# A change to a kernel

A Trainium2 kernel in Tile for eight cores. Each change is traced through the code before it is run; then its result is given, and at the end why.

## The inputs

From the reference program:

~~~python
D_MODEL = 2048
BATCH = 1
SEQ = 256
DEPTH = 2
ALPHA = (2.0 * DEPTH) ** 0.25
BETA = (8.0 * DEPTH) ** -0.25
LN_EPS = 1e-5
HEAD_DIM = 64
N_HEADS = D_MODEL // HEAD_DIM
N_KV = N_HEADS // 8
GROUP = N_HEADS // N_KV
WINDOW = 128
BLOCK = 128
QKV_DIM = (N_HEADS + 2 * N_KV) * HEAD_DIM
POOL_WINDOWS = (2, 4, 8, 16)
N_POOL_GROUPS = len(POOL_WINDOWS)
POOL_GC = D_MODEL // N_POOL_GROUPS
N_KEYS = 128
N_EXPERTS = N_KEYS * N_KEYS
PEER_HEADS = 8
PEER_TOPK = 16
PEER_DK = 128
PEER_CHUNK = 128
N_ATTN_LAYERS = (DEPTH + 1) // 2
N_POOL_LAYERS = DEPTH // 2
kernel_name = "hybrid_swa_pool_peer_deepnorm"
_drawn_inputs = setup_float32
def setup_float32(seed: int = 0) -> dict:
    key = jax.random.key(0)
    ks = jax.random.split(key, 14)
    f32 = jnp.float32
    x = jax.random.normal(ks[0], (BATCH, SEQ, D_MODEL), f32)
    w_qkv = jax.random.normal(ks[1], (N_ATTN_LAYERS, D_MODEL, QKV_DIM), f32) * D_MODEL ** -0.5
    col_scale = jnp.concatenate([jnp.ones(((N_HEADS + N_KV) * HEAD_DIM,), f32),
                                 jnp.full((N_KV * HEAD_DIM,), BETA, f32)])
    w_qkv = w_qkv * col_scale
    w_o = jax.random.normal(ks[2], (N_ATTN_LAYERS, N_HEADS * HEAD_DIM, D_MODEL), f32) * (
        (N_HEADS * HEAD_DIM) ** -0.5 * BETA)
    sinks = jax.random.normal(ks[3], (N_ATTN_LAYERS, N_HEADS), f32) * 0.5
    pool_w = jax.random.normal(ks[4], (N_POOL_LAYERS, N_POOL_GROUPS, POOL_GC, POOL_GC), f32) * (
        POOL_GC ** -0.5 * BETA)
    pool_scale = 1.0 + 0.02 * jax.random.normal(ks[5], (N_POOL_LAYERS, D_MODEL), f32)
    ln_gain = 1.0 + 0.02 * jax.random.normal(ks[6], (DEPTH, 2, D_MODEL), f32)
    ln_bias = 0.02 * jax.random.normal(ks[7], (DEPTH, 2, D_MODEL), f32)
    peer_w_query = jax.random.normal(ks[8], (DEPTH, D_MODEL, PEER_HEADS * 2 * PEER_DK), f32) * D_MODEL ** -0.5
    peer_sub_keys = jax.random.normal(ks[9], (DEPTH, PEER_HEADS, 2, N_KEYS, PEER_DK), f32) * PEER_DK ** -0.5
    peer_u = jax.random.normal(ks[10], (DEPTH, N_EXPERTS, D_MODEL), f32) * D_MODEL ** -0.5
    peer_v = jax.random.normal(ks[11], (DEPTH, N_EXPERTS, D_MODEL), f32) * (PEER_HEADS ** -0.5 * BETA)
    return {"x": x, "attn_w_qkv": w_qkv, "attn_w_o": w_o, "attn_sinks": sinks,
            "pool_w": pool_w, "pool_scale": pool_scale, "ln_gain": ln_gain, "ln_bias": ln_bias,
            "peer_w_query": peer_w_query, "peer_sub_keys": peer_sub_keys,
            "peer_u": peer_u, "peer_v": peer_v}
def setup_float32(seed=0):
    import zlib
    import numpy as np
    out = dict(_drawn_inputs(seed))
    spreads = {}
    factors = {'attn_sinks': 6.853, 'pool_scale': 18.957}
    for name, (base, spread) in spreads.items():
        noise = np.random.default_rng([zlib.crc32(name.encode()), seed]).standard_normal(out[name].shape)
        drawn = base * np.exp(spread * noise) if base else spread * noise
        out[name] = __import__('jax').numpy.asarray(drawn.astype(out[name].dtype))
    for name, factor in factors.items():
        out[name] = (out[name] * factor).astype(out[name].dtype)
    return out
def setup_inputs():
    return {k: jnp.asarray(v).astype(jnp.bfloat16) for k, v in setup_float32(0).items()}
~~~

## The kernel

This version passes the check below. Parts that the changes do not touch are left out, as marked.

~~~python
import numpy as np
import concourse.bass as bass
from concourse import mybir
from concourse.masks import make_identity
from concourse.kernels.custom_comms.mesh import (
    tile_mesh_allgather_device,
    tile_mesh_alltoall_device,
    tile_mesh_reducescatter_device,
)
BF = mybir.dt.bfloat16
F32 = mybir.dt.float32
U32 = mybir.dt.uint32
AF = mybir.ActivationFunctionType
OP = mybir.AluOpType
AX = mybir.AxisListType
CORES = ("core_a", "core_b", "hbm")
RG = [list(range(8))]
ALPHA = float((2.0 * 2) ** 0.25)
EPS = 1e-5
NEG = -3.0e38
def input_shard_spec():
    return {
        "attn_w_o": (None, CORES, None),
        "peer_w_query": (None, None, CORES),
        "peer_sub_keys": (None, CORES, None, None, None),
        "peer_u": (None, CORES, None),
        "peer_v": (None, CORES, None),
    }
def _slope_table():
    slopes = np.array([2.0 ** (-8.0 * (h + 1) / 32) for h in range(32)], np.float32)
    return np.stack([-slopes[4 * c:4 * c + 4].reshape(2, 2).T.reshape(4) for c in range(8)])
# ... lines 32 to 46 left out
def kernel(tc, ins, outs):
# ... lines 48 to 62 left out
    def bounded(v, lo, hi):
        return nc.s_assert_within(v, lo, hi, skip_runtime_bounds_check_because="partition_id is in range(8)")
# ... lines 65 to 70 left out
    ):
        def bank(pool, shape, dt=F32, tag="b"):
            return pool.tile(shape, dt, name="ps", tag=tag)
        loads = []
        DEPTH = 16384
        def dep(d, ins):
            tc.add_manual_dep(d.ins, ins.name,
                              mybir.DependencyInfo(mybir.DependencyClass.Sync, mybir.DependencyReason.DATA),
                              reason="keep the DMA queues short for the exchanges")
        def ld(out, in_, small=False, size=4096, after=()):
            d = nc.sync.dma_start(out=out, in_=in_)
            for a in after:
                dep(d, a.ins)
            if small:
                return d
            total = (loads[-1][1] if loads else 0) + size
            old = [x for x, t in loads if t <= total - DEPTH]
            if old:
                dep(d, old[-1])
            loads.append((d.ins, total))
            return d
        ident = per.tile([128, 128], BF, name="ident")
        make_identity(nc, ident[:])
        iotaT = per.tile([128, 128, 4], BF, name="iotaT")
        iotaR = per.tile([128, 128], BF, name="iotaR")
        mhalf = per.tile([128, 1], F32, name="mhalf")
        nc.vector.memset(mhalf[:], -0.5)
        res = [per.tile([128, 256], F32, name=f"res{h}") for h in range(2)]
        gb = {}
        blk = per.tile([128, 128], F32, name="blk")
        bt = per.tile([128, 3, 128], BF, name="bt")
        rc = per.tile([128, 2], F32, name="rc")
        pick = per.tile([128, 240], BF, name="pick")
        psc = per.tile([128, 256], BF, name="psc")
        pw = per.tile([128, 4, 256], BF, name="pw")
        UT = [[per.tile([128, 8, 512, 2], BF, name=f"ut{l}_{j}", tag=f"ut{j}") for j in range(4)]
              for l in range(2)]
        raws = {}
        def load_u(l, ch, between=(), halves=None, after=()):
            if halves:
                hv = [t[:].rearrange("q (e f) -> q e f", f=512) for t in halves]
            else:
# ... lines 113 to 115 left out
                else:
                    raw = per.tile([128, 8, 512], BF, name="raw", tag="raw", bufs=2)[:]
# ... lines 118 to 130 left out
        def flip_u(l, ch, parts=(0, 2)):
            dst = UT[l][ch // 2][:].bitcast(F32).rearrange("q c e o -> q c (e o)")
            n = 4 if parts == (0, 2) else 2
            for qt in parts:
                o = 256 * (ch % 2) + 64 * qt
                e = 2 * (qt % 2)
                rf = raws[l, ch][qt // 2].bitcast(F32)
                nc.vector.transpose(
                    dst[:, :, o:o + 32 * n].rearrange("q c (e j) -> q e c j", j=32),
                    rf[:, e:e + n, :].rearrange("q e (c i) -> q e c i", i=32),
                )
        def fq(l, ch, *parts):
            return lambda: flip_u(l, ch, parts or (0, 2))
        def load_wq(l):
            wq = per.tile([128, 8, 2, 256], BF, name="wq", tag="wq")
            src = ins["peer_w_query"][l].rearrange("(b c i p) n -> b i c p n", b=4, c=8, i=32, p=2)
            for b in range(4):
                ld(out=wq[32 * b:32 * b + 32], in_=src[b])
            kn = per.tile([128, 2, 128], BF, name="kn", tag="kn")
            ld(out=kn[:], in_=ins["peer_sub_keys"][l, 0].rearrange("p n k -> n p k"))
            return wq, kn
        def flip_keys(kn):
            pt = bank(pm, [128, 2, 128], BF)
            for p in range(2):
                nc.tensor.transpose(pt[:, p, :], kn[:, p, :], ident[:])
            kT = per.tile([128, 2, 128], BF, name="keysT", tag="keysT")
            nc.vector.tensor_copy(kT[:], pt[:])
            return kT
        def load_gb(i, j):
            g = per.tile([128, 256], BF, name=f"g{i}{j}", tag=f"g{j}")
            b = per.tile([128, 256], BF, name=f"b{i}{j}", tag=f"b{j}")
            for dst, nm in ((g, "ln_gain"), (b, "ln_bias")):
                ld(
                    out=dst[:],
                    in_=ins[nm][i, j].rearrange("(dc f) -> dc f", f=256).unsqueeze(1).broadcast_to([8, 16, 256]),
                    small=True,
                )
            gb[i, j] = (g, b)
        def ln_steps(red_, half, i, j, fin, want_f32=True, on_pool=False):
            box = {}
            def fill(fills):
                for f in fills:
                    f()
            def s1():
                red = red_() if callable(red_) else red_
                z = box["z"] = per.tile([128, 256], F32, name="z", tag="z")
                st = box["st"] = per.tile([128, 6], F32, name="st", tag="st", bufs=2)
                sq = box["sq"] = per.tile([128, 256], F32, name="sq", tag="sq")
# ... lines 179 to 188 left out
            def mm():
                st = box["st"]
                ps = box["ps"] = bank(pm, [128, 2])
                nc.tensor.matmul(ps[:, 0:1], blk[:], st[:, 0:1], start=True, stop=True)
                nc.tensor.matmul(ps[:, 1:2], blk[:], st[:, 1:2], start=True, stop=True)
            def s2(*fills):
# ... lines 195 to 203 left out
                if on_pool:
                    xb = per.tile([128, 256], BF, name="xb", tag="xb", bufs=2)
# ... lines 206 to 214 left out
                xb = per.tile([128, 256], BF, name="xb", tag="xb", bufs=2)
# ... lines 216 to 223 left out
        class Sends:
            def __init__(self, stream=None, **outs):
                self.outs = outs
                self.left = list(outs)
                self.cm = tc.collective(replica_groups=RG, shared_outs=[o[1] for o in outs.values()],
                                        sems=len(outs), stream=stream)
                self.cc = self.cm.__enter__()
                self.sems = dict(zip(outs, self.cc.sems))
            def send(self, name, in_, **kw):
                tile, ap = self.outs[name]
                inc = self.cc.remote_dma_broadcast_einops(ap, in_, remote_sem=self.sems[name], **kw)
                self.cc.wait_inc(self.sems[name], inc, acquire=[ap])
                self.left.remove(name)
                if not self.left:
                    self.cm.__exit__(None, None, None)
                return tile
        def xT_tile():
            xT = per.tile([128, 8, 4, 2, 16, 2], BF, name="xT", tag="x4", bufs=3)
            return xT, xT[:].rearrange("q r k d t p -> q r (k d t p)")
        def xn_tile():
            xn = per.tile([128, 8, 256], BF, name="xn", tag="x4", bufs=3)
            return xn, xn[:]
        def parts_tile():
            parts = per.tile([128, 8, 256], BF, name="parts", tag="x4", bufs=3)
            return parts, parts[:]
        def pr_tile():
            pr = per.tile([128, 3, 16], BF, name="pr", tag="pr", bufs=2)
            return pr, pr[:]
        def G_tile():
            G = per.tile([128, 8, 16, 16], BF, name="G", tag="G")
            return G, G[:].rearrange("q r n t -> q r (n t)")
        def yr_tile(tag="red", bufs=1):
            yr = per.tile([128, 256], BF, name="yr", tag=tag, bufs=bufs)
            return yr, yr[:]
        grp_of = {}
        def gather_T(xb, key):
            xl = per.tile([128, 4, 2, 16, 2], BF, name="xl", tag="xl", bufs=2)
            nc.vector.transpose(
                xl[:].bitcast(F32).rearrange("q k d t o -> q (k d t o)"),
                xb[:].bitcast(F32),
            )
            return grp_of[key].send(key, xl[:].rearrange("q k d t p -> q (k d t p)"), repeat="R q f -> S q R f")
        def gather_nat(xb, key):
            return grp_of[key].send(key, xb[:], repeat="R (dc t) f -> S (R t) dc f", sizes=dict(dc=8, t=16))
        def open_sends(stream=None, **outs):
            g = Sends(stream, **outs)
            for k in outs:
                grp_of[k] = g
        def reduce_scatter(big):
            red = per.tile([128, 256], BF, name="red", tag="red")
            tile_mesh_reducescatter_device(tc, red[:], big[:], "R (S t) (dc f) -> S (dc t) f",
                                           sizes=dict(S=8, t=16, dc=8, f=256), replica_groups=RG)
            return red
        def exchange(big, key):
            return grp_of[key].send(key, big[:], rearrange="R (S t) (dc f) -> S (dc t) R f",
                                    sizes=dict(S=8, t=16, dc=8, f=256))
        def add_up(parts, pool):
            ps = bank(pool, [128, 256])
            for r in range(8):
                nc.tensor.matmul(ps[:], ident[:], parts[:, r, :], start=r == 0, stop=r == 7)
            return ps
        evacs = []
        def evac_rows(accs, both=True):
            big = per.tile([128, 2048], BF, name="big", tag="big")
            evacs.clear()
            for n in range(4):
                if both and n % 2 == 0:
                    evacs.append(nc.vector.tensor_copy(big[:, 512 * n:512 * n + 512], accs[n][:]))
                else:
                    evacs.append(nc.scalar.copy(big[:, 512 * n:512 * n + 512], accs[n][:]))
            return big
        def interleave(main, side):
            todo = sorted(side)
            for i, m in enumerate(main):
                while todo and todo[0] * 2 <= i:
                    for f in side[todo.pop(0)]:
                        f()
                m()
            for k in todo:
                for f in side[k]:
                    f()
        xT_of = {}
        ENG = mybir.EngineType
        order = tc.manual_schedule(engines={ENG.PE, ENG.DVE, ENG.Activation, ENG.Pool, ENG.SP})
        order.__enter__()
        with tc.sbuf_pool(name="att", bufs=1) as att:
            xs = [att.tile([128, 2048], BF, name=f"x{h}") for h in range(2)]
            slp = att.tile([128, 4], F32, name="slp")
# ... lines 312 to 314 left out
            wqa = att.tile([128, 16, 256], BF, name="wqa")
            for g in range(2):
                ld(out=wqa[:, 8 * g:8 * g + 8, :], in_=wsrc[:, 8 * g:8 * g + 8, bass.ds(pid * 256, 256)], small=True)
            wka = att.tile([128, 16, 128], BF, name="wka")
            ld(out=wka[:, :, 0:64], in_=wsrc[:, :, bass.ds(bounded(2048 + (pid >> 1) * 64, 2048, 2240), 64)], small=True)
            dist = att.tile([128, 256], F32, name="dist")
# ... lines 321 to 326 left out
            bias = att.tile([128, 2, 4, 256], BF, name="bias")
            bval = att.tile([128, 4, 256], F32, name="bval")
# ... lines 329 to 331 left out
            snk = att.tile([128, 2, 2], BF, name="snk")
            ld(out=snk[:].rearrange("q a b -> q (a b)"),
               in_=ins["attn_sinks"][:, bass.ds(pid * 4, 4)].broadcast_to([128, 4]), small=True)
            wva = att.tile([128, 16, 64], BF, name="wva")
            ld(out=wva[:], in_=wsrc[:, :, bass.ds(bounded(2304 + (pid >> 1) * 64, 2304, 2496), 64)], small=True)
            ld(out=xs[1][:], in_=ins["x"][0, 128:256, :])
            wo = att.tile([128, 2, 2048], BF, name="wo")
# ... lines 339 to 341 left out
            resb = att.tile([128, 2, 256], BF, name="resb")
            def ld_res(h):
                ld(out=resb[:, h, :],
                   in_=ins["x"][0, bass.ds(pid * 16 + 128 * h, 16), :].rearrange("t (dc f) -> dc t f", f=256), small=True)
# ... lines 346 to 351 left out
            warm = att.tile([128, 2], BF, name="warm")
            nc.vector.memset(warm[:], 0.0)
            warmed = att.tile([128, 8, 2], BF, name="warmed")
# ... lines 355 to 359 left out
            wexp = att.tile([128, 1], F32, name="wexp")
            nc.scalar.activation(wexp[:], mhalf[:], AF.Exp)
            open_sends(parts0=parts_tile(), xT00=xT_tile())
            xT = [att.tile([128, 16, 128], BF, name=f"xTa{h}") for h in range(2)]
            xps = {}
            def flip_x(h, pool):
                xps[h] = []
                for g in range(2):
                    pt = bank(pool, [128, 8, 128], BF)
                    for k in range(8):
                        nc.tensor.transpose(pt[:, k, :], xs[h][:, 128 * (8 * g + k):128 * (8 * g + k) + 128], ident[:])
                    xps[h].append(pt)
            def evac_x(h, eng):
                for g in range(2):
                    dst = xT[h][:, 8 * g:8 * g + 8, :]
                    if eng[g] == "v":
                        nc.vector.tensor_copy(dst, xps[h][g][:])
                    else:
                        nc.scalar.copy(dst, xps[h][g][:])
            snf = att.tile([128, 4], F32, name="snf")
            qT = [att.tile([128, 2, 128], BF, name=f"qT{h}") for h in range(2)]
            kT = att.tile([128, 256], BF, name="kTa")
            vv = att.tile([128, 2, 128], BF, name="vv")
            def att_q(h, halves=(0, 1)):
                if 0 in halves:
                    box["pq", h] = bank(pacc, [128, 2, 128])
                pq = box["pq", h]
                for g in halves:
                    for m in range(2):
                        for k in range(8 * g, 8 * g + 8):
                            nc.tensor.matmul(pq[:, m, :], wqa[:, k, 128 * m:128 * m + 128], xT[h][:, k, :],
                                             start=(m, k) == (0, 0), stop=(m, k) == (1, 15))
                if 1 in halves:
                    nc.scalar.mul(qT[h][:], pq[:], 0.125)
            def att_k(h):
                pk = bank(pacc, [128, 128])
                for k in range(16):
                    nc.tensor.matmul(pk[:], wka[:, k, :], xT[h][:, k, :],
                                     start=k == 0, stop=k == 15)
                nc.vector.tensor_copy(kT[:, 128 * h:128 * h + 128], pk[:])
            def att_v(h):
                pv = bank(pacc, [128, 128])
                for k in range(16):
                    nc.tensor.matmul(pv[:], xT[h][:, k, :], wva[:, k, :].unsqueeze(1).broadcast_to([128, 2, 64]),
                                     start=k == 0, stop=k == 15)
                nc.scalar.copy(vv[:, h, :], pv[:])
            box = {}
            def scores(h):
                W = 128 * (h + 1)
                s0 = 256 - W
                sc = att.tile([128, 4, W], F32, name=f"sc{h}")
                mx = att.tile([128, 6, 4], F32, name=f"mx{h}")
                pss = []
                for par in range(2):
                    ps = bank(pm, [128, 2, W])
                    for hl in range(2):
                        nc.tensor.matmul(ps[:], ident[:], bias[:, hl, 2 * par:2 * par + 2, s0:256], start=hl == 0, stop=False)
                    for hp in range(2):
                        nc.tensor.matmul(ps[:, hp, :], qT[h][64 * par:64 * par + 64, hp, :],
                                         kT[64 * par:64 * par + 64, 0:W], start=False, stop=hp == 1)
                    nc.vector.tensor_reduce(out=mx[:, 0, 2 * par:2 * par + 2], in_=ps[:], axis=AX.X, op=OP.max)
                    pss.append(ps)
                nc.vector.tensor_tensor(out=mx[:, 0, :], in0=mx[:, 0, :], in1=snf[:], op=OP.max)
                nc.vector.tensor_scalar(out=mx[:, 1, :], in0=mx[:, 0, :], scalar1=-1.0, scalar2=None, op0=OP.mult)
                nc.vector.tensor_tensor(out=mx[:, 2, :], in0=snf[:], in1=mx[:, 0, :], op=OP.subtract)
                box[h] = (sc, mx, pss)
            def exps(h):
                sc, mx, pss = box[h]
                for s in range(4):
                    nc.scalar.activation(sc[:, s, :], pss[s // 2][:, s % 2, :], AF.Exp, bias=mx[:, 1, s:s + 1],
                                         accum_out=mx[:, 3, s:s + 1])
                nc.scalar.activation(mx[:, 4, :], mx[:, 2, :], AF.Exp)
            def norm(h):
                W = 128 * (h + 1)
                sc, mx, pss = box[h]
                nc.vector.tensor_tensor(out=mx[:, 3, :], in0=mx[:, 3, :], in1=mx[:, 4, :], op=OP.add)
                nc.vector.reciprocal(mx[:, 5, :], mx[:, 3, :])
                pb = att.tile([128, 4, W], BF, name=f"pb{h}")
                for s in range(4):
                    if h == 0 or s % 2 == 0:
                        nc.vector.tensor_scalar(out=pb[:, s, :], in0=sc[:, s, :], scalar1=mx[:, 5, s:s + 1],
                                                scalar2=None, op0=OP.mult)
                    else:
                        nc.scalar.mul(pb[:, s, :], sc[:, s, :], mx[:, 5, s:s + 1])
                box["pb", h] = pb
            def probs(h):
                pb = box["pb", h]
                pT = box["pT", h] = att.tile([128, h + 1, 4, 128], BF, name=f"pT{h}")
                pt = bank(pm, [128, h + 1, 4, 128], BF)
                for blkk in range(h + 1):
                    for s in range(4):
                        nc.tensor.transpose(pt[:, blkk, s, :], pb[:, s, 128 * blkk:128 * blkk + 128], ident[:])
                nc.scalar.copy(pT[:], pt[:])
            def heads(h):
                pT = box["pT", h]
                po = bank(pm, [128, 4, 128])
                for blkk in range(h + 1):
                    nc.tensor.matmul(po[:], vv[:, blkk, :], pT[:, blkk], start=blkk == 0, stop=blkk == h)
                oT = box["oT", h] = att.tile([128, 2, 128], BF, name=f"oT{h}")
                nc.scalar.copy(oT[0:64], po[0:64, 0:2, :])
                nc.scalar.copy(oT[64:128], po[64:128, 2:4, :])
            reds = {}
            def att_out(h):
                oT = box["oT", h]
                accs = []
                for n in range(4):
                    a = bank(pacc, [128, 512])
                    for hp in range(2):
                        nc.tensor.matmul(a[:], oT[:, hp, :], wo[:, hp, 512 * n:512 * n + 512], start=hp == 0, stop=hp == 1)
                    accs.append(a)
                big = evac_rows(accs, both=False)
                reds[h] = reduce_scatter(big) if h else exchange(big, "parts0")
            def fin_T(l, h):
                def f(xb):
                    xT_of[l, h] = gather_T(xb, f"xT{l}{h}")
                return f
            def spin(n):
                ps = bank(ph, [128, 512])
                for _ in range(n):
                    nc.tensor.matmul(ps[:], ident[:], wo[:, 0, 0:512], start=True, stop=True)
            flip_x(0, pm)
            evac_x(0, "va")
            nc.vector.tensor_tensor(out=bias[:, 1], in0=bval[:], in1=bias[:, 0], op=OP.subtract)
            att_q(0)
            nc.vector.tensor_copy(wka[:, :, 64:128], wka[:, :, 0:64])
# ... lines 485 to 489 left out
            att_v(0)
            flip_x(1, ph)
            evac_x(1, "av")
            probs(0)
# ... lines 494 to 496 left out
            att_out(0)
            lnA = ln_steps(lambda: add_up(reds[0], ph), 0, 0, 0, fin_T(0, 0))
            for h in range(2):
                nc.gpsimd.tensor_copy(res[h][:], resb[:, h, :])
            flip_u(0, 0)
            load_u(0, 4)
# ... lines 503 to 519 left out
            keysT0 = flip_keys(kn0)
            open_sends("route", xT01=xT_tile(), pr00=pr_tile(), G00=G_tile(), pr01=pr_tile())
            lnB = ln_steps(reds[1], 1, 0, 0, fin_T(0, 1))
            flip_u(0, 2)
        with tc.sbuf_pool(name="vp", bufs=1, reuse_waits="tile") as vp:
            V = [[vp.tile([128, 2048], BF, name=f"v0_{n}", tag=f"v{n}") for n in range(16)], []]
            V_ORDER = [list(range(16)), list(range(4, 16)) + list(range(4))]
            def load_v(l, a=0, b=16, after=()):
                for n in V_ORDER[l][a:b]:
                    for e in range(2):
                        ld(out=V[l][n][:, 1024 * e:1024 * e + 1024],
                           in_=ins["peer_v"][l, 128 * n:128 * n + 128, 1024 * e:1024 * e + 1024], after=after)
                        after = ()
            class Route:
                def __init__(self, l, h, wq, keysT):
                    self.l, self.h, self.wq, self.keysT = l, h, wq, keysT
                    self.ohs = {}
                def qs(self):
                    self.q()
                    self.s()
                def q(self):
                    xT = xT_of[self.l, self.h]
                    pq = bank(pm, [128, 2, 128])
                    for p in range(2):
                        for k in range(16):
                            c, par = k // 2, k % 2
                            nc.tensor.matmul(pq[:, p, :], self.wq[:, c, par, 128 * p:128 * p + 128],
                                             xT[:, :, c % 4, c // 4, :, par], start=k == 0, stop=k == 15)
                    qs = self.qT = per.tile([128, 2, 128], BF, name="qs", tag="qs", bufs=2)
                    nc.scalar.copy(qs[:], pq[:])
                def s(self):
                    qs = self.qT
                    ps = self.ps = bank(pm, [128, 2, 128])
                    for p in range(2):
                        nc.tensor.matmul(ps[:, p, :], qs[:, p, :], self.keysT[:, p, :], start=True, stop=True)
                def top1(self, sides=(0, 1)):
                    ps = self.ps
                    if 0 in sides:
                        self.sv = per.tile([128, 2, 16], F32, name="sv", tag="sv", bufs=2)
                        self.si = per.tile([128, 2, 16], U32, name="si", tag="si", bufs=2)
                        self.w = per.tile([128, 2, 128], F32, name="w", tag="w", bufs=1)
# ... lines 561 to 567 left out
                def top2(self):
                    sv, si = self.sv, self.si
                    cd = per.tile([128, 256], F32, name="cd", tag="cd", bufs=1)
                    nc.vector.tensor_tensor(
                        out=cd[:].rearrange("q (a b) -> q a b", b=16),
                        in0=sv[:, 0, :].unsqueeze(2).broadcast_to([128, 16, 16]),
                        in1=sv[:, 1, :].unsqueeze(1).broadcast_to([128, 16, 16]), op=OP.add)
                    bst = per.tile([128, 20], F32, name="bst", tag="bst", bufs=2)
                    pos = per.tile([128, 16], U32, name="pos", tag="pos", bufs=2)
                    cd2 = per.tile([128, 256], F32, name="cd2", tag="w", bufs=1)
# ... lines 578 to 580 left out
                    ex = per.tile([128, 16], F32, name="ex", tag="ex", bufs=2)
                    nc.vector.tensor_scalar(out=bst[:, 16:17], in0=bst[:, 0:1], scalar1=-0.5, scalar2=None, op0=OP.mult)
                    th = per.tile([128, 2, 16], F32, name="th", tag="th", bufs=1)
                    nc.scalar.activation(th[:, 0, :], bst[:, 0:16], AF.Tanh, bias=bst[:, 16:17], scale=0.5)
                    nc.vector.max_index(out=pos[:, 0:8], in_max=bst[:, 0:8], in_values=cd[:])
                    nc.vector.max_index(out=pos[:, 8:16], in_max=bst[:, 8:16], in_values=cd2[:])
                    ij = per.tile([128, 2, 16], U32, name="ij", tag="ij", bufs=2)
                    nc.vector.tensor_scalar(out=ij[:, 0, :], in0=pos[:], scalar1=4, scalar2=None, op0=OP.logical_shift_right)
                    nc.vector.tensor_scalar(out=ij[:, 1, :], in0=pos[:], scalar1=15, scalar2=None, op0=OP.bitwise_and)
                    ijb = per.tile([128, 2, 2, 16], BF, name="ijb", tag="ijb", bufs=2)
                    nc.vector.tensor_copy(ijb[:, 0], ij[:])
                    nc.vector.tensor_copy(ijb[:, 1], si[:])
                    eq = per.tile([128, 2, 16, 16], BF, name="eq", tag="eq", bufs=1)
                    nc.vector.tensor_tensor(out=eq[:], in0=iotaR[:, 0:16].unsqueeze(1).unsqueeze(1).broadcast_to([128, 2, 16, 16]),
                                            in1=ijb[:, 0].unsqueeze(3).broadcast_to([128, 2, 16, 16]), op=OP.is_equal)
                    nc.vector.tensor_scalar(out=th[:, 1, :], in0=th[:, 0, :], scalar1=-1.0, scalar2=1.0, op0=OP.mult, op1=OP.add)
                    nc.vector.reciprocal(th[:, 1, :], th[:, 1, :])
                    nc.vector.scalar_tensor_tensor(out=ex[:], in0=th[:, 0, :], scalar=1.0, in1=th[:, 1, :], op0=OP.add,
                                                   op1=OP.mult, accum_out=bst[:, 17:18])
                    nc.vector.reciprocal(bst[:, 18:19], bst[:, 17:18])
                    pk = self.pk = per.tile([128, 48], BF, name="pk", tag="pk", bufs=2)
                    nc.vector.tensor_tensor(out=eq[:], in0=eq[:],
                                            in1=ijb[:, 1].unsqueeze(2).broadcast_to([128, 2, 16, 16]), op=OP.mult)
                    nc.vector.tensor_scalar(out=pk[:, 32:48], in0=ex[:], scalar1=bst[:, 18:19], scalar2=None, op0=OP.mult)
                    with nc.allow_low_precision("one-hot sums of integers up to 127 are exact in bf16"):
                        nc.vector.tensor_reduce(out=pk[:, 0:32].rearrange("q (p k) -> q p k", k=16), in_=eq[:], axis=AX.X, op=OP.add)
                def picks(self):
                    pp = bank(pm, [48, 128], BF)
                    nc.tensor.transpose(pp[:], self.pk[:], ident[:])
                    pks = per.tile([48, 128], BF, name="pks", tag="pks", bufs=2)
                    nc.vector.tensor_copy(pks[:], pp[:])
                    key = f"pr{self.l}{self.h}"
                    self.pr = grp_of[key].send(key, pks[:], rearrange="R (x k) (S t) -> S (R k) x t",
                                               sizes=dict(x=3, k=16, S=8, t=16))
                def g(self, tg, pool):
                    self.oh(tg)
                    self.gm(tg, pool)
                def oh(self, tg):
                    pr = self.pr
                    o1 = per.tile([128, 128, 4], BF, name="o1", tag="o1", bufs=2)
                    o2 = per.tile([128, 128, 4], BF, name="o2", tag="o2", bufs=2)
                    ix = [pr[:, i, 4 * tg:4 * tg + 4].unsqueeze(1).broadcast_to([128, 128, 4]) for i in range(3)]
                    nc.vector.tensor_tensor(out=o2[:], in0=iotaT[:], in1=ix[1], op=OP.is_equal)
                    nc.vector.tensor_tensor(out=o1[:], in0=iotaT[:], in1=ix[0], op=OP.is_equal)
                    nc.vector.tensor_tensor(out=o2[:], in0=o2[:], in1=ix[2], op=OP.mult)
                    self.ohs[tg] = (o1, o2)
                def gm(self, tg, pool):
                    if tg == 0:
                        self.Gs = (per.tile([128, 8, 16, 16], BF, name="Gs", tag="x4", bufs=3) if self.h == 1
                                   else per.tile([128, 8, 16, 16], BF, name="Gs", tag="big"))
                    Gs = self.Gs
                    o1, o2 = self.ohs.pop(tg)
                    pg = bank(pool, [128, 4, 128])
                    for t in range(4):
                        nc.tensor.matmul(pg[:, t, :], o2[:, :, t], o1[:, :, t], start=True, stop=True)
                    dst = Gs[:, :, :, 4 * tg:4 * tg + 4].rearrange("q s n t -> q (s n) t")
                    self.last = nc.scalar.copy(dst, pg[:].rearrange("q t n -> q n t"))
                    if tg == 3:
                        key = f"G{self.l}{self.h}"
                        src = Gs[:].rearrange("q s n t -> q s (n t)")
                        if key in grp_of:
                            self.G = grp_of[key].send(key, src, rearrange="R P S F -> S P R F")
                        else:
                            self.G, dst = G_tile()
                            tile_mesh_alltoall_device(tc, dst, src, replica_groups=RG, stream="route")
            class Experts:
                def __init__(self, l, h, r, groups=(0, 4, 8, 12, 16)):
                    self.l, self.h, self.r, self.groups = l, h, r, groups
                    self.a = None
                def h_piece(self, n, half):
                    xT = xT_of[self.l, self.h]
                    if n == 0 and half == 0:
                        self.a = per.tile([128, 16, 128], BF, name="a", tag="a", bufs=2)
                    g0 = max(g for g in self.groups if g <= n)
                    g1 = min(g for g in self.groups if g > n)
                    if n == g0 and half == 0:
                        self.hp = bank(ph, [128, 4, 128])
                    for k in range(8 * half, 8 * half + 8):
                        c, par = k // 2, k % 2
                        nc.tensor.matmul(self.hp[:, n - g0, :], UT[self.l][n // 4][:, c, 128 * (n % 4):128 * (n % 4) + 128, par],
                                         xT[:, :, c % 4, c // 4, :, par], start=k == 0, stop=k == 15)
                    if n == g1 - 1 and half == 1:
                        nc.scalar.activation(self.a[:, g0:g1, :], self.hp[:, 0:g1 - g0, :], AF.Gelu)
                def apply(self, n4):
                    G = self.r.G
                    av = self.a[:, 4 * n4:4 * n4 + 4, :].rearrange("q n (r t) -> q n r t", t=16)
                    nc.vector.tensor_tensor(out=av, in0=av,
                                            in1=G[:, :, 4 * n4:4 * n4 + 4, :].rearrange("q r n t -> q n r t"), op=OP.mult)
                def v_piece(self, i, half):
                    n = V_ORDER[self.l][i]
                    if i == 0 and half == 0:
                        self.accs = [bank(pacc, [128, 512]) for _ in range(4)]
                    for d in (2 * half, 2 * half + 1):
                        nc.tensor.matmul(self.accs[d][:], self.a[:, n, :], V[self.l][n][:, 512 * d:512 * d + 512],
                                         start=i == 0, stop=i == 15)
                def fin(self, **kw):
                    big = evac_rows(self.accs, **kw)
                    if (self.l, self.h) != (0, 0):
                        return reduce_scatter(big)
                    parts = exchange(big, "parts1")
                    return lambda: add_up(parts, pm)
                def hs(self):
                    return [lambda n=n, h=h: self.h_piece(n, h) for n in range(16) for h in range(2)]
                def vs(self):
                    return [lambda n=n, h=h: self.v_piece(n, h) for n in range(16) for h in range(2)]
            xnat = [None, None]
            xg = [None, None]
            def fin_nat(h):
                def f(xb):
                    xnat[h] = gather_nat(xb, f"xn{h}")
                return f
            gp = bounded(nc.vector.partition_id() >> 1, 0, 3)
            pbox = {}
            def pool1(h):
                xg[h] = per.tile([128, 512], BF, name=f"xg{h}")
                nc.vector.tensor_copy(xg[h][:], xnat[h][:].rearrange("q a b -> q (a b)")[:, bass.ds(gp * 512, 512)])
                pmx = bank(ph, [128, 4, 128])
                for k in range(4):
                    nc.tensor.matmul(pmx[:, k, :], xg[h][:, 128 * k:128 * k + 128], bt[:, h, :], start=True, stop=h == 0)
                    if h == 1:
                        nc.tensor.matmul(pmx[:, k, :], xg[0][:, 128 * k:128 * k + 128], bt[:, 2, :], start=False, stop=True)
                mT = pbox[h] = per.tile([128, 4, 128], BF, name="mT", tag="o1", bufs=2)
                nc.scalar.copy(mT[:], pmx[:])
            def pool2(h):
                mT = pbox[h]
                py = bank(pm, [128, 256])
                for k in range(4):
                    nc.tensor.matmul(py[:], mT[:, k, :], pw[:, k, :], start=k == 0, stop=k == 3)
                yb = per.tile([128, 256], BF, name="yb", tag="xb", bufs=2)
                nc.vector.scalar_tensor_tensor(out=yb[:], in0=py[:], scalar=rc[:, h:h + 1], in1=psc[:], op0=OP.mult, op1=OP.mult)
                yr = grp_of[f"yr{h}"].send(f"yr{h}", yb[:], rearrange="R (S t) f -> S (R t) f", sizes=dict(S=8, t=16))
                lnp[h] = ln_steps(yr, h, 1, 0, fin_T(1, h))
            lnp = {}
            lnv = {}
            lnf = {}
            def put_out(h, xo, parts=1):
                n = 8 // parts
                for p in range(parts):
                    (nc.scalar if p % 2 else nc.sync).dma_start(out=out[0, 128 * h:128 * h + 128, 256 * n * p:256 * n * p + 256 * n],
                                      in_=xo[:, n * p:n * p + n, :].rearrange("q a b -> q (a b)"))
            def store0(xb):
                put_out(0, gather_nat(xb, "xo0"))
            rA = Route(0, 0, wq0, keysT0)
            rB = Route(0, 1, wq0, keysT0)
            eA = Experts(0, 0, rA, (0, 4, 8, 11, 14, 16))
            eB = Experts(0, 1, rB, (0, 4, 8, 10, 14, 16))
            def small_loads():
                load_gb(0, 1)
                ld(out=bt[:], in_=bt_t[bass.ds(pid, 1)].rearrange("o p a t -> (o p) a t"), small=True)
                ld(out=pick[:], in_=pick_t[:, :], small=True)
                ld(out=rc[:], in_=rc_t[bass.ds(pid, 1)].rearrange("o p a -> (o p) a"), small=True)
                ld(out=psc[:], in_=ins["pool_scale"][:, bass.ds(pid * 256, 256)].broadcast_to([128, 256]), small=True)
                ld(
                    out=pw[:],
                    in_=ins["pool_w"][0, bass.ds(grp, 1), :, bass.ds(bounded((pid & 1) * 256, 0, 256), 256)]
                    .rearrange("o (k p) n -> p (o k) n", p=128))
            def fu(l, ch, nxt=None):
                def f():
                    flip_u(l, ch)
                    if nxt is not None:
                        load_u(l, nxt)
                return f
            hA, hB = eA.hs(), eB.hs()
            nx = {}
            def next_wq():
                nx["wq"], nx["kn"] = load_wq(1)
            def next_keys():
                nx["keysT"] = flip_keys(nx["kn"])
            def ev(out_, e, l, h, j, fin, both=True, **kw):
                out_[h] = ln_steps(e.fin(both=both), h, l, j, fin, **kw)
            rA.q()
            load_v(0, 0, 3)
            interleave(hA[:22], {
                0.5: [rA.s, fq(0, 3), lambda: rA.top1((0,))],
                1: [lnB[0], fq(0, 4, 0, 1)],
# ... lines 756 to 772 left out
            interleave(eA.vs(), {
                0: [rB.top1, rB.top2],
                9: [rB.picks, lambda: open_sends("route", G01=G_tile(), parts1=parts_tile())],
                12.5: [lambda: rB.g(0, pm)],
                13.5: [lambda: rB.g(1, pm)],
# ... lines 778 to 780 left out
            ev(lnv, eA, 0, 0, 1, fin_nat(0))
            load_u(1, 2, after=list(evacs))
            interleave(hB[20:], {
                1: [fu(1, 1, 3), lambda: eB.apply(0), lambda: eB.apply(1), next_wq],
# ... lines 785 to 787 left out
            def route1():
                r1.append(Route(1, 0, nx["wq"], nx["keysT"]))
                r1.append(Route(1, 1, nx["wq"], nx["keysT"]))
                r1[0].q()
            def more_v():
                V[1].extend(vp.tile([128, 2048], BF, name=f"v1_{n}", tag=f"v{n}") for n in range(16))
                load_v(1, 0, 8)
            spare = [vp.tile([128, 2048], BF, name=f"spare{n}", tag=f"v{n}") for n in range(4)]
            interleave(eB.vs(), {
                0: [lambda: open_sends(xn0=xn_tile(), yr0=yr_tile(), xT10=xT_tile())],
                0.25: [lambda: lnv[0][1](), fq(1, 2, 1), fq(1, 2, 2), fq(1, 2, 3), lambda: load_u(1, 4), lambda: load_gb(1, 0),
                      lambda: eB.apply(2), lambda: eB.apply(3), fq(1, 3, 0), fq(1, 3, 1)],
# ... lines 800 to 808 left out
            rA.top1()
            ev(lnv, eB, 0, 1, 1, fin_nat(1), both=False, on_pool=True)
            rA.top2()
            eA = Experts(1, 0, rA)
            eB = Experts(1, 1, rB)
            interleave(eA.hs(), {
                1: [lambda: open_sends("route", pr10=pr_tile(), xn1=xn_tile(), G10=G_tile(),
                                           yr1=yr_tile("raw", 2), xT11=xT_tile(), pr11=pr_tile())],
                5: [lnv[1][0]],
                8: [rA.picks, fq(1, 6, 2, 3)],
                8.5: [lambda: lnv[1][1](), lambda: rA.oh(0), lambda: rA.oh(1)],
                11: [lambda: rA.gm(0, pacc), lambda: rA.oh(2)],
                11.5: [lambda: rA.gm(1, pacc), lambda: rA.oh(3)],
                12: [lambda: rA.gm(2, pacc), fq(1, 7, 0, 1)],
                13: [lambda: rA.gm(3, pacc), lambda: load_v(1, 8, 16, after=(rA.last,)), lambda: load_gb(1, 1), fq(1, 7, 2, 3)],
                15: [lambda: pool1(1)],
            })
            for n4 in (1, 2, 3, 0):
                eA.apply(n4)
            interleave(eA.vs(), {
                0: [lambda: pool2(1)],
                2.5: [lambda: lnp[1][0]()],
                4.5: [lambda: lnp[1][1]()],
                9.5: [rB.q],
                10: [rB.s, rB.top1, rB.top2],
            })
            bigA = evac_rows(eA.accs, both=False)
            interleave(eB.hs(), {
                2.5: [rB.picks, lambda: lnf.update({0: ln_steps(reduce_scatter(bigA), 0, 1, 1, store0, want_f32=False)})],
                5.5: [lambda: rB.g(0, pacc)],
                6.5: [lambda: rB.g(1, pacc)],
                7.5: [lambda: rB.g(2, pacc)],
                8.5: [lambda: rB.g(3, pacc)],
            })
            for n4 in range(4):
                eB.apply(n4)
            bigB = per.tile([128, 2048], BF, name="big", tag="big")
            partsB = per.tile([128, 2048], BF, name="partsB", tag="x4", bufs=3)
            xo1 = xn_tile()[0]
            cols = (0, 512, 1024, 1536, 1792, 2048)
            blocks = list(zip(cols, cols[1:]))
            legs = {1: (0, 1024), 3: (1024, 1792), 4: (1792, 2048)}
            open_sends(**{f"p{i}": (partsB, partsB[:, a:b]) for i, (a, b) in legs.items()}, xo0=xn_tile(),
                       **{f"xo1{p}": (xo1, xo1[:, 2 * p:2 * p + 2, :]) for p in range(4)})
            hl = per.tile([128, 2, 256], BF, name="hl", tag="o1", bufs=2)
            nc.vector.tensor_scalar(out=hl[:, 0, :], in0=res[1][:], scalar1=ALPHA, scalar2=None, op0=OP.mult)
            nc.vector.scalar_tensor_tensor(out=hl[:, 1, :], in0=res[1][:], scalar=ALPHA, in1=hl[:, 0, :], op0=OP.mult,
                                           op1=OP.subtract)
            zps = [bank(ph, [128, 256]) for _ in range(2)]
            def take(a, b):
                for d in range(a // 256, b // 256):
                    for zp in zps:
                        nc.tensor.matmul(zp[:], pick[:, 112 - 16 * d:240 - 16 * d], partsB[:, 256 * d:256 * d + 256],
                                         start=False, stop=d == 7)
            st = per.tile([128, 6], F32, name="st", tag="st", bufs=2)
            sq = per.tile([128, 256], F32, name="sq", tag="sq")
            for i, (a, b) in enumerate(blocks):
                acc = bank(pacc, [128, b - a])
                for n in range(16):
                    nc.tensor.matmul(acc[:], eB.a[:, n, :], V[1][n][:, a:b], start=n == 0, stop=n == 15)
                    if (i, n) == (0, 8):
                        lnf[0][0]()
                    if (i, n) == (1, 0):
                        lnf[0][1]()
                        for j in range(2):
                            for zp in zps:
                                nc.tensor.matmul(zp[:], ident[:], hl[:, j, :], start=j == 0, stop=False)
                    if (i, n) in ((2, 15), (4, 15)):
                        take(*legs[i - 1])
                nc.scalar.copy(bigB[:, a:b], acc[:])
                if i in legs:
                    a, b = legs[i]
                    grp_of[f"p{i}"].send(f"p{i}", bigB[:, a:b], rearrange="R (S t) f -> S (R t) f", sizes=dict(S=8, t=16))
            pmean, psqs = [bank(pm, [128, 1]) for _ in range(2)]
            take(*legs[4])
            nc.vector.tensor_reduce(out=st[:, 0:1], in_=zps[0][:], axis=AX.X, op=OP.add)
            nc.scalar.activation(sq[:], zps[1][:], AF.Square, accum_out=st[:, 1:2])
            nc.tensor.matmul(pmean[:], blk[:], st[:, 0:1], start=True, stop=True)
            nc.tensor.matmul(psqs[:], blk[:], st[:, 1:2], start=True, stop=True)
            g, b = gb[1, 1]
            nc.vector.tensor_scalar(out=st[:, 2:3], in0=pmean[:], scalar1=-1.0, scalar2=None, op0=OP.mult)
            nc.vector.tensor_scalar(out=st[:, 5:6], in0=st[:, 2:3], scalar1=pmean[:], scalar2=EPS, op0=OP.mult, op1=OP.add)
            nc.vector.tensor_tensor(out=st[:, 3:4], in0=psqs[:], in1=st[:, 5:6], op=OP.add)
            nc.gpsimd.tensor_tensor(out=st[:, 4:5], in0=st[:, 3:4], in1=mhalf[:], op=OP.pow)
            nc.vector.scalar_tensor_tensor(out=sq[:], in0=zps[0][:], scalar=st[:, 2:3], in1=g[:], op0=OP.add, op1=OP.mult)
            xb = per.tile([128, 256], BF, name="xb", tag="xb", bufs=2)
            nc.vector.scalar_tensor_tensor(out=xb[:], in0=sq[:], scalar=st[:, 4:5], in1=b[:], op0=OP.mult, op1=OP.add)
            for p in range(4):
                grp_of[f"xo1{p}"].send(f"xo1{p}", xb[32 * p:32 * p + 32, :], repeat="R (dc t) f -> S (R t) dc f",
                                       sizes=dict(dc=2, t=16))
            put_out(1, xo1, 4)
            order.__exit__(None, None, None)
~~~

## The check

Each version is built for the chip and then run in the instruction-level simulator with its race detector on. The run must end, and the outputs must be finite and agree with the reference within bounds. A version can fail by a data race, a semaphore race, a deadlock, NaN or inf, wrong values, a read of memory that it has not written, or a refusal by the build. The simulator fills memory that was never written with NaN and refuses most reads of bytes that still belong to an earlier tile. Tile gives a tile its slot at its first write; tiles of one tag take their slots in the order in which the code first writes them, while other ready work may be reordered; a deadlock over slots is found when the kernel is built.

## Change 1, to the kernel above

~~~diff
--- before.py
+++ after.py
@@ -719,7 +719,10 @@
                     (nc.scalar if p % 2 else nc.sync).dma_start(out=out[0, 128 * h:128 * h + 128, 256 * n * p:256 * n * p + 256 * n],
                                       in_=xo[:, n * p:n * p + n, :].rearrange("q a b -> q (a b)"))
             def store0(xb):
-                put_out(0, gather_nat(xb, "xo0"))
+                xo0, dst = xn_tile()
+                tile_mesh_allgather_device(tc, dst, xb[:], "R (dc t) f -> S (R t) dc f", sizes=dict(dc=8, t=16),
+                                           replica_groups=RG)
+                put_out(0, xo0)
             rA = Route(0, 0, wq0, keysT0)
             rB = Route(0, 1, wq0, keysT0)
             eA = Experts(0, 0, rA, (0, 4, 8, 11, 14, 16))
@@ -843,26 +846,16 @@
             for n4 in range(4):
                 eB.apply(n4)
             bigB = per.tile([128, 2048], BF, name="big", tag="big")
-            partsB = per.tile([128, 2048], BF, name="partsB", tag="x4", bufs=3)
+            redB = per.tile([128, 256], BF, name="red", tag="red")
+            nc.vector.memset(redB[96:128, :], 0.0)
+            partsB = per.tile([128, 256], BF, name="partsB", tag="o1", bufs=2)
             xo1 = xn_tile()[0]
-            cols = (0, 512, 1024, 1536, 1792, 2048)
-            blocks = list(zip(cols, cols[1:]))
-            legs = {1: (0, 1024), 3: (1024, 1792), 4: (1792, 2048)}
-            open_sends(**{f"p{i}": (partsB, partsB[:, a:b]) for i, (a, b) in legs.items()}, xo0=xn_tile(),
-                       **{f"xo1{p}": (xo1, xo1[:, 2 * p:2 * p + 2, :]) for p in range(4)})
-            hl = per.tile([128, 2, 256], BF, name="hl", tag="o1", bufs=2)
-            nc.vector.tensor_scalar(out=hl[:, 0, :], in0=res[1][:], scalar1=ALPHA, scalar2=None, op0=OP.mult)
-            nc.vector.scalar_tensor_tensor(out=hl[:, 1, :], in0=res[1][:], scalar=ALPHA, in1=hl[:, 0, :], op0=OP.mult,
-                                           op1=OP.subtract)
-            zps = [bank(ph, [128, 256]) for _ in range(2)]
-            def take(a, b):
-                for d in range(a // 256, b // 256):
-                    for zp in zps:
-                        nc.tensor.matmul(zp[:], pick[:, 112 - 16 * d:240 - 16 * d], partsB[:, 256 * d:256 * d + 256],
-                                         start=False, stop=d == 7)
+            zps = bank(ph, [128, 256])
+            z = per.tile([128, 256], F32, name="z", tag="z")
             st = per.tile([128, 6], F32, name="st", tag="st", bufs=2)
             sq = per.tile([128, 256], F32, name="sq", tag="sq")
-            for i, (a, b) in enumerate(blocks):
+            cols = (0, 512, 1024, 1536, 1792, 2048)
+            for i, (a, b) in enumerate(zip(cols, cols[1:])):
                 acc = bank(pacc, [128, b - a])
                 for n in range(16):
                     nc.tensor.matmul(acc[:], eB.a[:, n, :], V[1][n][:, a:b], start=n == 0, stop=n == 15)
@@ -870,19 +863,25 @@
                         lnf[0][0]()
                     if (i, n) == (1, 0):
                         lnf[0][1]()
-                        for j in range(2):
-                            for zp in zps:
-                                nc.tensor.matmul(zp[:], ident[:], hl[:, j, :], start=j == 0, stop=False)
-                    if (i, n) in ((2, 15), (4, 15)):
-                        take(*legs[i - 1])
                 nc.scalar.copy(bigB[:, a:b], acc[:])
-                if i in legs:
-                    a, b = legs[i]
-                    grp_of[f"p{i}"].send(f"p{i}", bigB[:, a:b], rearrange="R (S t) f -> S (R t) f", sizes=dict(S=8, t=16))
+                if i in (1, 3):
+                    a = cols[i - 1]
+                    o = a // 16
+                    tile_mesh_reducescatter_device(tc, redB[o:o + (b - a) // 16, :], bigB[:, a:b],
+                                                   "R (S t) (dc f) -> S (dc t) f",
+                                                   sizes=dict(S=8, t=16, dc=(b - a) // 256, f=256), replica_groups=RG)
+                if i == 3:
+                    open_sends(last=(partsB, partsB[:]),
+                               **{f"xo1{p}": (xo1, xo1[:, 2 * p:2 * p + 2, :]) for p in range(4)})
+                    nc.vector.scalar_tensor_tensor(out=z[:], in0=res[1][:], scalar=ALPHA, in1=redB[:], op0=OP.mult,
+                                                   op1=OP.add)
+                if i == 4:
+                    grp_of["last"].send("last", bigB[:, a:b], rearrange="R (S t) f -> S (R t) f", sizes=dict(S=8, t=16))
+            nc.tensor.matmul(zps[:], pick[:, 0:128], partsB[:], start=True, stop=True)
             pmean, psqs = [bank(pm, [128, 1]) for _ in range(2)]
-            take(*legs[4])
-            nc.vector.tensor_reduce(out=st[:, 0:1], in_=zps[0][:], axis=AX.X, op=OP.add)
-            nc.scalar.activation(sq[:], zps[1][:], AF.Square, accum_out=st[:, 1:2])
+            nc.vector.scalar_tensor_tensor(out=z[:], in0=z[:], scalar=1.0, in1=zps[:], op0=OP.mult, op1=OP.add,
+                                           accum_out=st[:, 0:1])
+            nc.scalar.activation(sq[:], z[:], AF.Square, accum_out=st[:, 1:2])
             nc.tensor.matmul(pmean[:], blk[:], st[:, 0:1], start=True, stop=True)
             nc.tensor.matmul(psqs[:], blk[:], st[:, 1:2], start=True, stop=True)
             g, b = gb[1, 1]
@@ -890,7 +889,7 @@
             nc.vector.tensor_scalar(out=st[:, 5:6], in0=st[:, 2:3], scalar1=pmean[:], scalar2=EPS, op0=OP.mult, op1=OP.add)
             nc.vector.tensor_tensor(out=st[:, 3:4], in0=psqs[:], in1=st[:, 5:6], op=OP.add)
             nc.gpsimd.tensor_tensor(out=st[:, 4:5], in0=st[:, 3:4], in1=mhalf[:], op=OP.pow)
-            nc.vector.scalar_tensor_tensor(out=sq[:], in0=zps[0][:], scalar=st[:, 2:3], in1=g[:], op0=OP.add, op1=OP.mult)
+            nc.vector.scalar_tensor_tensor(out=sq[:], in0=z[:], scalar=st[:, 2:3], in1=g[:], op0=OP.add, op1=OP.mult)
             xb = per.tile([128, 256], BF, name="xb", tag="xb", bufs=2)
             nc.vector.scalar_tensor_tensor(out=xb[:], in0=sq[:], scalar=st[:, 4:5], in1=b[:], op0=OP.mult, op1=OP.add)
             for p in range(4):
~~~

### Trace

1. Hunks in order.
 - `store0`: `gather_nat(xb, "xo0")` becomes a fresh `xn_tile()` (tag "x4", 3 slots) filled by `tile_mesh_allgather_device` on the default stream, then `put_out(0, xo0)`.
 - Tail set-up: `partsB` shrinks from [128, 2048] on "x4" to [128, 256] on "o1"; new `redB` [128, 256] BF on "red" (1 slot), with `memset(redB[96:128])`; `hl`, the two `zps` and `take` go; one `zps` bank from `ph`; new `z` F32 on tag "z"; the early `open_sends` goes.
 - Block loop: the residual matmuls and `take` calls go; reduce-scatters at i = 1 and 3 into `redB`; `open_sends` with `last` and `xo1p` at i = 3; `z = ALPHA*res[1] + redB`; `last` sent at i = 4.
 - Statistics: a `pick[:, 0:128]` matmul, z updated with `accum_out`, square from z.
 - The normalisation reads z.

2. Reduce-scatter geometry. cols = (0, 512, 1024, 1536, 1792, 2048). At i = 1, b = 1024, a = cols[0] = 0, o = 0; the size is 1024 // 16 = 64 rows, dc = 4; S(8) x t(16) = 128 input rows; each core receives (dc t) = 64 rows of f = 256. Output `redB[0:64]`. At i = 3, b = 1792, a = cols[2] = 1024, o = 64, (1792-1024)//16 = 48 rows, dc = 3; output `redB[64:112]`. The shapes agree. Row dc*16+t is the order that `res` has (`t (dc f) -> dc t f`), so columns 1024..1791 belong in rows 64..111. That also agrees.

3. The remaining rows 112:128. `memset(redB[96:128, :], 0.0)` starts at partition 96, a quadrant start, and covers 96..127. The second reduce-scatter overwrites 96..111, leaving 112..127 zero. Is the memset before that overwrite? It is written first, on the same tile; Tile tracks overlapping writes of a tile and adds the wait. Every byte of `redB` has a writer before `z` reads it: 0:64, 64:112, 112:128.

4. First write of `redB` and the "red" slot. Tag "red", bufs=1. Earlier users: `yr_tile()` for yr0, and `reduce_scatter` results: reds[1], the layer-0 h=1 result, and `reduce_scatter(bigA)`, whose consumer is `lnf[0]`. The memset is issued on DVE, in manual order, when the code reaches it. The engines PE, DVE, Activation, Pool and SP are all under `order = tc.manual_schedule(...)`. The memset is therefore placed before everything that follows it on DVE, and it is the first write of `redB`, so it needs the one "red" slot.
   Who holds that slot? `lnf.update({0: ln_steps(reduce_scatter(bigA), 0, 1, 1, store0, want_f32=False)})` made `red` = R_A. Its reader is `s1` in `ln_steps`, i.e. `lnf[0][0]`. The passing kernel calls that at `(i, n) == (0, 8)`, inside the block loop: `lnf[0][0]()`. The changed kernel keeps this call there, after the memset in program order.

5. Is R_A read anywhere before the memset? At 2.5 of `eB.hs()` `ln_steps` is only constructed; its body defines `box`, `fill`, `s1`, `mm`, `s2`; the printed part reads `red = red_() if callable(red_) else red_` inside `s1`. `reduce_scatter` returns a tile, not a callable, so the reading is in `s1`. Lines 179 to 188 and 195 to 203 of `ln_steps` are left out, but `red` is a local name of `s1`, and nothing printed calls `s1` for `lnf[0]` between 2.5 and (0, 8). No `interleave` side entry of `eB.hs()` holds `lnf[0][0]`.

6. What does the order then demand? On DVE, by program order: memset(redB), then the `s1` instructions that read R_A. The memset needs the "red" slot; the slot is freed by R_A's release, which depends on all R_A's accessors; the accessors include `s1`, later than the memset. Does `s1` read R_A on DVE, or elsewhere? The z computation is in the left-out lines, so the engine is not shown. If it is DVE, the cycle is direct: a later DVE instruction must precede an earlier one. If it were another engine, would the cycle open?
   Under an in-order Pool or Activation queue, those `s1` instructions come after only blocks and copies unrelated to `redB`, so an s1 reader there could run first and free the slot, and the memset would simply wait. So the engine matters unless the mechanism is otherwise closed.

7. Check against the passing code for a hint. The removed tail tiles give the form for the same step: `nc.vector.scalar_tensor_tensor(out=..., in0=res[1][:], scalar=ALPHA, in1=redB...)`, and the `s1` operand may be a PSUM tile, since `lnA` passes `lambda: add_up(reds[0], ph)`, and `fin` for (0, 0) returns `add_up(parts, pm)`. The same `s1` code serves both. The Trainium skill's PSUM page states that GpSimd has no access to PSUM, so the reader is VectorE or ScalarE. `s1` must form ALPHA*res + red, a two-tensor operation with a bf16 tile or a PSUM bank; the ScalarE page gives an ACTIVATE as func(scale * in + bias), with scale and bias immediates or per-partition pointers, so it does not add two [128, 256] tensors. The reader of `red` in that sum is therefore on VectorE, even though its line is unseen.

8. Could the tile allocation reorder around this? Tiles of one tag are first written in code order: R_A by the reduce-scatter, then `redB`. DVE is listed in the manual schedule, so the memset cannot be postponed past `s1`. Nor does the slot pass early: the first-write rule puts the claim at the memset, not at `per.tile(...)`, but the memset itself stands before the loop. The same goes for any schedule.

9. Other tags, briefly. `z` on tag "z": first write is `scalar_tensor_tensor(out=z[:]...)` at i = 3, after `lnf[0][0]` and `lnf[0][1]` at (0, 8) and (1, 0), so the preceding z has had its steps. `sq` has its first write in the final Square. `partsB` on "o1", 2 slots: earlier o1 tiles are consumed by `gm(3)` of rB. `xo0` on "x4": claimed through the allgather when `lnf[0][1]` calls `fin`; earlier x4 users include `Gs` of h=1 and `xT11`, read by `eB.hs()`, already issued before the loop. `xo1` is likely claimed through the collective that `open_sends` opens at i = 3.

10. `pick[:, 0:128]` for the last leg: the old `take` used 112-16*7 = 0 for d = 7, so the slice matches and gives rows 112..127. `zps` is one 256-column fp32 output with `start=True`; the update of z has a single PSUM operand. Values look right if the schedule existed.

11. Reduce-scatter on partial `redB` rows and `open_sends` mid-loop: the internals of the collective are not printed, and nothing here is claimed on them.

12. Weighing. The arithmetic, rows and operands hold. The certain fault on every schedule is the "red" slot: the memset of `redB` sits on DVE ahead of `lnf[0][0]`, the last DVE reader of the previous "red" tile, and bufs=1 gives it nowhere else to go. The forecast is a deadlock over slots, found when the kernel is built.

Verdict before the run: it deadlocks (chance of passing: 4 in 100).

### Result

The version deadlocked.

~~~text
concourse.bass_interp.DeadlockException: Deadlock detected!
Tile red_2872 (needed by I-2873, InstMemset from kernel.py::850) is waiting for a slot of tag 'red' (without tag= or offset=, a tile's tag is its name) of pool 'per' (bufs=1); all of that tag's slots are held by red_2585.
If the tiles on a line above must be live at the same time, raise bufs= for their tag or give some of them another tag.
Core 0, ins I-2893, InstTensorScalarPtr from kernel.py::185 deadlocked waiting for instruction I-2873, InstMemset from kernel.py::850 to start in instruction I-2893
Core 0, ins I-2894, InstTensorScalarPtr from kernel.py::187 deadlocked waiting for instruction I-2893, InstTensorScalarPtr from kernel.py::185 to complete in instruction I-2894
Core 0, ins I-2906, InstMatmult from kernel.py::192 deadlocked waiting for instruction I-2893, InstTensorScalarPtr from kernel.py::185 to complete in instruction I-2906
Core 0, ins I-2907, InstMatmult from kernel.py::193 deadlocked waiting for instruction I-2894, InstTensorScalarPtr from kernel.py::187 to complete in instruction I-2907
Core 0, ins I-2907, InstMatmult from kernel.py::193 deadlocked waiting for instruction I-2906, InstMatmult from kernel.py::192 to start in instruction I-2907
Core 0, ins I-2908, InstTensorScalarPtr from kernel.py::200 deadlocked waiting for instruction I-2906, InstMatmult from kernel.py::192 to complete in instruction I-2908
Core 0, ins I-2908, InstTensorScalarPtr from kernel.py::200 deadlocked waiting for instruction I-2907, InstMatmult from kernel.py::193 to complete in instruction I-2908
Core 0, ins I-2908, InstTensorScalarPtr from kernel.py::200 deadlocked waiting for instruction I-2894, InstTensorScalarPtr from kernel.py::187 to start in instruction I-2908
Core 0, ins I-2909, InstTensorScalarPtr from kernel.py::201 deadlocked waiting for instruction I-2908, InstTensorScalarPtr from kernel.py::200 to complete in instruction I-2909
Core 0, ins I-2909, InstTensorScalarPtr from concourse/k
~~~

## Trying a fix

Steps 4 to 6 found it: the message's I-2873, `InstMemset` of `red_2872`, needs the one "red" slot (bufs=1) held by `red_2585`, the result of `reduce_scatter(bigA)`, while I-2893, from line 185, waits for I-2873 to start. A repair must put the memset behind every step of `lnf[0]`.

~~~diff
--- before.py
+++ after.py
@@ -848,5 +848,4 @@
             bigB = per.tile([128, 2048], BF, name="big", tag="big")
             redB = per.tile([128, 256], BF, name="red", tag="red")
-            nc.vector.memset(redB[96:128, :], 0.0)
             partsB = per.tile([128, 256], BF, name="partsB", tag="o1", bufs=2)
             xo1 = xn_tile()[0]
@@ -864,4 +863,5 @@
                     if (i, n) == (1, 0):
                         lnf[0][1]()
+                        nc.vector.memset(redB[96:128, :], 0.0)
                 nc.scalar.copy(bigB[:, a:b], acc[:])
                 if i in (1, 3):
~~~

Both `lnf[0]` steps now precede the first write of `redB`, so its slot can be freed. The memset still precedes the reduce-scatters at i = 1 and 3, so rows 96 to 111 keep the reduced values, and rows 112 to 127 stay zero. No slot or byte is added. The remaining risk is what the deadlock hid: partial-row reduce-scatters, the later `open_sends` and the allgather in `store0`, whose internals are not printed. The printed "x4", "o1" and "z" uses look free in time. Chance of passing: 77 in 100.

The patched version passed the check.

The pass confirms that the slot cycle is gone and bears out what the forecast left open; the version was not run on a chip. The patch cures the fault, keeps the whole change and gives up only the early zeroing. "must put the memset behind every step of `lnf[0]`" is too strong: likely behind `lnf[0][0]()` at (0, 8) would do, since `red` is local to `s1`, a reading past left-out lines. Nor is moving the memset the only possible repair: the message itself names more `bufs=` or another tag, if the memory allows it.

## Why change 1 failed

`tc.manual_schedule` lists `ENG.DVE`, so VectorE keeps the written order, and a tile claims its slot at its first write. Where a reader of a one-slot tag's old tile runs on the engine of the new tile's first write, or waits for work queued behind that write, it must therefore be written before it. Before the change, no new "red" tile was written between `reduce_scatter(bigA)` and its reader, so `lnf[0][0]()` could stand inside the block loop. That the waiting VectorE instruction is itself that reader is likely; its line is left out.

On a chip. The build stops while the instructions are being ordered, so no program exists and nothing reaches a chip.

The trace in hindsight. Steps 4 to 6 decided it. Step 7 is false where it says "the removed tail tiles give the form" with `in1=redB...`: that line is an added one; the removed one has `in1=hl[:, 0, :]` and `op1=OP.subtract`. Its conclusion, a reader on VectorE, was inferred past left-out lines and fits the message. Step 8's "any schedule" and step 12's "every schedule" say too much: the cycle needs VectorE's manual order, since without it Tile may place the ready `s1` work ahead of the waiting memset. Step 9's moment for `xo0` rests on the unseen end of `s2` and its moment for `xo1` on the unprinted internals of the collective, and step 10's "rows 112..127" on an unseen `pick` table. The patched version's pass settles, for the check, the doubts of steps 9 to 11 on the other tags, `pick` and mid-loop sends.

To carry over. When a change adds a tile to a one-slot tag under a manual schedule, find every reader of the tag's previous tile, even inside a closure called later. Check that each one that runs on the engine of the new tile's first write, or waits for work queued behind that write, is written before it.
